# A change to a kernel

A Trainium2 kernel in raw Bass. Each change is traced through the code before it is run; then its result is given, and at the end why.

## The inputs

From the reference program:

~~~python
D_MODEL = 1024
BATCH = 1
SEQ = 512
DEPTH = 1
EPS = 1e-6
NEG_INF = -1e30
N_ATTN_HEADS = 8
ATTN_HEAD_DIM = 64
ATTN_V_DIM = 2 * ATTN_HEAD_DIM
QK_WIDTH = N_ATTN_HEADS * 2 * ATTN_HEAD_DIM
ATTN_WIDTH = N_ATTN_HEADS * ATTN_V_DIM
ROT_DIM = ATTN_HEAD_DIM // 4
ROPE_THETA = 500000.0
Q_BLOCK = 128
POOL_WINDOWS = (2, 4, 8, 16)
N_POOL_GROUPS = len(POOL_WINDOWS)
POOL_WIDTH = D_MODEL
POOL_GROUP_DIM = POOL_WIDTH // N_POOL_GROUPS
IN_WIDTH = 2 * QK_WIDTH + ATTN_WIDTH + POOL_WIDTH
N_BRANCHES = 2
N_MOD = 6
PEER_HEADS = 8
N_KEYS = 128
N_EXPERTS = N_KEYS * N_KEYS
PEER_QUERY_DIM = 256
PEER_HALF = PEER_QUERY_DIM // 2
PEER_TOPK = 16
PEER_TOKEN_BLOCK = 128
kernel_name = "hybrid_pool_diffattn_peer_block"
_drawn_inputs = setup_inputs
def setup_inputs(seed: int = 0) -> dict:
    key = jax.random.key(seed)
    ks = jax.random.split(key, 26)
    f32 = jnp.float32
    D, L = D_MODEL, DEPTH
    def nrm(k, shape, scale):
        return jax.random.normal(k, shape, f32) * scale
    return {
        'x': nrm(ks[0], (BATCH, SEQ, D), 1.0),
        'c': nrm(ks[1], (BATCH, D), 1.0),
        'positions': jax.random.randint(ks[2], (BATCH, 1), 0, 4096, jnp.int32) + jnp.arange(SEQ, dtype=jnp.int32)[None, :],
        'norm_mix_gain': 1.0 + nrm(ks[3], (L, D), 0.05),
        'norm_ffn_gain': 1.0 + nrm(ks[4], (L, D), 0.05),
        'w_ada': nrm(ks[5], (L, D, N_MOD * D), D ** -0.5),
        'b_ada': nrm(ks[6], (L, N_MOD * D), 0.02),
        'w_in': nrm(ks[7], (L, D, IN_WIDTH), D ** -0.5),
        'w_gate': nrm(ks[8], (L, D, N_BRANCHES * D), D ** -0.5),
        'b_gate': nrm(ks[9], (L, N_BRANCHES * D), 0.02),
        'pool_w': nrm(ks[10], (L, N_POOL_GROUPS, POOL_GROUP_DIM, POOL_GROUP_DIM), POOL_GROUP_DIM ** -0.5),
        'pool_scale': 1.0 + nrm(ks[11], (L, POOL_WIDTH), 0.1),
        'lambda_q1': nrm(ks[12], (L, ATTN_HEAD_DIM), 0.1),
        'lambda_k1': nrm(ks[13], (L, ATTN_HEAD_DIM), 0.1),
        'lambda_q2': nrm(ks[14], (L, ATTN_HEAD_DIM), 0.1),
        'lambda_k2': nrm(ks[15], (L, ATTN_HEAD_DIM), 0.1),
        'attn_subln_gain': 1.0 + nrm(ks[16], (L, ATTN_WIDTH), 0.05),
        'w_branch_pool': nrm(ks[17], (L, POOL_WIDTH, D), POOL_WIDTH ** -0.5),
        'w_branch_attn': nrm(ks[18], (L, ATTN_WIDTH, D), ATTN_WIDTH ** -0.5),
        'w_out': nrm(ks[19], (L, D, D), D ** -0.5),
        'peer_w_query': nrm(ks[20], (L, D, PEER_HEADS * PEER_QUERY_DIM), D ** -0.5),
        'peer_sub_keys': nrm(ks[21], (L, 2, N_KEYS, PEER_HALF), PEER_HALF ** -0.5),
        'peer_down': nrm(ks[22], (L, N_EXPERTS, D), D ** -0.5),
        'peer_up': nrm(ks[23], (L, N_EXPERTS, D), 0.3),
        'final_norm_gain': 1.0 + nrm(ks[24], (D,), 0.05),
    }
def setup_inputs(seed=0):
    import zlib
    import numpy as np
    out = dict(_drawn_inputs(seed))
    spreads = {}
    factors = {'b_gate': 8.0,
     'lambda_q1': 3.389,
     'lambda_q2': 8.0,
     'lambda_k2': 3.013,
     'attn_subln_gain': 3.405,
     'norm_ffn_gain': 3.048}
    for name, (base, spread) in spreads.items():
        noise = np.random.default_rng([zlib.crc32(name.encode()), seed]).standard_normal(out[name].shape)
        drawn = base * np.exp(spread * noise) if base else spread * noise
        out[name] = __import__('jax').numpy.asarray(drawn.astype(out[name].dtype))
    for name, factor in factors.items():
        out[name] = (out[name] * factor).astype(out[name].dtype)
    return out
~~~

## The kernel

This version passes the check below. Parts that the changes do not touch are left out, as marked.

~~~python
import concourse.bass as bass
from concourse import mybir
from contextlib import ExitStack
import itertools
import numpy as np
P = 128
D = 1024
S = 512
KT = D // P
TB = S // P
CH = 256
HEADS = 8
HD = 64
# ... lines 14 to 17 left out
PH = 8
# ... lines 19 to 21 left out
GB = 2
# ... lines 23 to 25 left out
RING = 4
# ... lines 27 to 32 left out
STEP_DOTS = 2
# ... lines 34 to 42 stand in the diff
MAGIC = 12582912.0
# ... lines 44 to 46 left out
C_W = 401 + 128
# ... lines 48 to 54 stand in the diff
        if s == "q":
            plan += [(t, c) for c in range(4) for t in ("q", "k", "v")]
        elif s not in ("k", "v"):
            plan += [(s, c) for c in range(n)]
    return plan
CHUNKS = chunk_plan()
FIRST = {s: CHUNKS.index((s, 0)) for s, _ in STAGES}
ADA_LATE = {("xp", 1): 1, ("xp", 2): 1, ("xp", 3): 1, ("branchP", 0): 1, ("branchP", 1): 1, ("branchP", 2): 1,
            ("branchP", 3): 2, ("gateB", 0): 2, ("gateB", 1): 2, ("gateB", 2): 2, ("gateB", 3): 2}
def stream_plan():
    order = [("ada", j, r) for j in range(2) for r in range(4)]
    late = [("ada", j, r) for j in range(2, 6) for r in range(4)]
    for n, item in enumerate(CHUNKS):
        order.append(("w", n))
        for _ in range(ADA_LATE.get(item, 0)):
            order.append(late.pop(0))
    assert not late
    return order
# ... lines 73 to 82 stand in the diff
UNITS = [(h, qb) for h in range(HEADS) for qb in range(TB)]
UNIT_AT = {12 * c + s: 8 * c + n for c in range(4) for n, s in enumerate(PAIR_SLOTS[c])}
TURN_AT = {12 * (c - 1) + s: 4 * c + r for c in range(4) for r, s in enumerate((4, 7, 10, 13))}
POST_AT = 47
# ... lines 87 to 90 left out
def quads_before(i):
# ... lines 92 to 119 stand in the diff
TILE_AT = {(k, i): n for n, (k, i, _) in enumerate(TILES)}
def bank_plan():
    banks, at = [], {"wide": 0, "woven": 0}
    for kind, _, _ in TILES:
# ... lines 124 to 126 left out
    before = [max((m for m in range(n) if banks[m] == banks[n]), default=None) for n in range(len(banks))]
# ... lines 128 to 131 left out
    who = TILES[n][2]
    return who, sum(1 for t in TILES[:n + 1] if t[2] == who)
def layer(nc, consts, chans, rows, xT_d, pos_d, subk_d, ada_d, wdram, downT, down, up, x1d, gated, out):
# ... lines 135 to 137 left out
    with ExitStack() as ctx:
        def sem(name):
            return ctx.enter_context(nc.semaphore(name))
# ... lines 141 to 143 left out
        def place(name, shape, dt, kb):
            lead = int(kb * 1024) - base
            with ExitStack() as tmp:
                if lead > 0:
                    tmp.enter_context(nc.sbuf_tensor(name + "_lead", [P, lead // 4], f32))
                t = tmp.enter_context(nc.sbuf_tensor(name, shape, dt))
            return t
        low = [0.25]
        def small(name, shape, dt=f32):
# ... lines 153 to 159 left out
        ones = small("ones", [P, P])
# ... lines 161 to 166 left out
        modc = small("modc", [P, 48])
        scaleA = small("scaleA", [P, KT])
        scaleF = small("scaleF", [P, KT])
        eps_t = small("eps_t", [P, 1])
        neglam = small("neglam", [P, 1])
        lamt = small("lamt", [P, 4])
# ... lines 173 to 185 left out
        whi = place("whi", [P, 2, KT, CH], f32r, 36)
        wlo = place("wlo", [P, 2, KT, CH], f32r, 52)
        hT_hi = place("hT_hi", [P, KT, S], f32r, 68)
        hT_lo = place("hT_lo", [P, KT, S], f32r, 84)
        xT = place("xT", [P, KT, S], f32, 100)
        r1_hi = place("r1_hi", [P, KT, S], f32r, 100)
        r1_lo = place("r1_lo", [P, KT, S], f32r, 116)
# ... lines 193 to 205 left out
        ya_hi = place("ya_hi", [P, KT, S], f32r, 132)
        ya_lo = place("ya_lo", [P, KT, S], f32r, 148)
# ... lines 208 to 210 left out
        sigB = place("sigB", [P, KT, S], f32, 148)
# ... lines 212 to 224 stand in the diff
        s_all = place("s_all", [P, PH, 2, 2, NKEYS], f32, 100)
        at = [116.0]
        def scratch(name, shape, dt=f32, upto=132):
# ... lines 228 to 259 left out
        x1stage = place("x1stage", [P, TB, D], f32, 180)
        x1tok = place("x1tok", [P, TB, D], f32, 12)
# ... lines 262 to 265 left out
        bank = ctx.enter_context(nc.psum_tensor("bank", [P, 8, S], f32))
# ... lines 267 to 269 left out
        xR_in = sem("xR_in")
# ... lines 271 to 273 left out
        hi_ready = sem("hi_ready")
        lo_ready = sem("lo_ready")
        tile_ready = sem("tile_ready")
        act_emptied = sem("act_emptied")
        dve_emptied = sem("dve_emptied")
# ... lines 279 to 282 left out
        ada_done = sem("ada_done")
# ... lines 284 to 290 stand in the diff
        sin_arg = sem("sin_arg")
# ... lines 292 to 308 left out
        sig_ready = sem("sig_ready")
        o_ready = sem("o_ready")
        x1sq_ready = sem("x1sq_ready")
        h2_ready = sem("h2_ready")
        s1_done = sem("s1_done")
# ... lines 314 to 320 stand in the diff
        idx_ready = sem("idx_ready")
# ... lines 322 to 324 left out
        stream_in = [sem(f"stream_in{n}") for n in range(RING)]
# ... lines 326 to 346 left out
        def wait_emptied(eng, kind, index):
            who, n = emptied(kind, index)
            eng.wait_ge(act_emptied if who == "act" else dve_emptied, n)
        def raw_arrived(eng, n):
# ... lines 351 to 359 stand in the diff
            sp.dma_start(chan[:, :], chans).then_inc(const_in, 16)
            sp.dma_start(xT[:, :, :], xT_d).then_inc(xT_in, 16)
            for n, item in enumerate(STREAM):
# ... lines 363 to 371 left out
                sp.dma_start(raw[:, n % RAW_SLOTS, :], src).then_inc(raw_in[n % RAW_SLOTS], 16)
                if n == 2:
# ... lines 374 to 391 stand in the diff
                src = downT[n] if n < ET else up[(n - ET) * P:(n - ET + 1) * P, :]
                sp.dma_start(stream[:, n % RING, :], src).then_inc(stream_in[n % RING], 16)
# ... lines 394 to 400 stand in the diff
                    sp.dma_start(gain_row[:, :], rows[:, 0:D]).then_inc(fin_in, 16)
            for tb in range(TB):
                sp.wait_ge(out_ready, tb + 1)
                sp.dma_start(out[(tb + GB) % TB], yrow[:, (tb + GB) % TB, :]).then_inc(out_stored, 16)
            sp.wait_ge(out_stored, 16 * TB)
        @block.tensor
        def _(pe):
# ... lines 408 to 414 left out
            def mean(rhs, b=6):
                for k in range(len(rhs)):
                    last = pe.matmul(bank[:, b, :], ones[:, :], rhs[k], start=(k == 0),
                                     stop=(k == len(rhs) - 1))
                last.then_inc(mean_ready, 1)
# ... lines 420 to 496 left out
            def woven(g):
# ... lines 498 to 505 left out
# ... lines 506 to 516 stand in the diff
                        last = pe.transpose(bank[:, BANK[t], j * P:(j + 1) * P],
                                            src[:, 4 * half + j, tb * P:(tb + 1) * P], ident)
                    last.then_inc(tile_ready, 1)
                    t += 1
                return t
            def score(t, u):
                c = u % 8
                free_bank(t)
                if u == 0:
                    pe.wait_ge(pos_in, 48)
                wait_emptied(pe, "queryB" if u >= 8 else "queryA", 2 * c + 1)
                for tb in range(2):
                    for m in range(2):
                        last = pe.matmul(bank[:, BANK[t], (2 * tb + m) * P:(2 * tb + m + 1) * P],
                                         q2T[:, c % 2, m, tb * P:(tb + 1) * P], subk[:, m, :],
                                         start=True, stop=True)
                last.then_inc(tile_ready, 1)
                return t + 1
            t = 0
# ... lines 536 to 545 stand in the diff
                            pe.wait_ge(ada_acc, 6)
# ... lines 547 to 571 stand in the diff
# ... lines 572 to 579 left out
                elif stage == "v":
                    for tb in range(TB):
# ... lines 582 to 587 left out
                        last.then_inc(tile_ready, 1)
                        t += 1
                else:
                    for m in range(2):
                        free_bank(t)
# ... lines 593 to 614 stand in the diff
# ... lines 615 to 663 left out
        def _(act):
            def whi_make(n):
                if n >= len(CHUNKS):
                    return
                raw_arrived(act, AT["w", n])
                if n >= 2:
                    w_done(act, n - 2)
                act.activation(whi[:, n % 2], raw_w(n), ACT.Copy).then_inc(hi_ready, 1)
            def tile(kind, i):
# ... lines 673 to 683 stand in the diff
            act.wait_ge(xT_in, 16)
# ... lines 685 to 691 stand in the diff
                act.activation(hT_hi[:, k, :], tmp1[:, k, :], ACT.Identity, bias=modc[:, k:k + 1])\
                   .then_inc(ahi_ready, 1)
# ... lines 694 to 777 left out
            def woven_end():
                for h in (HEADS - 2, HEADS - 1):
                    o_high(h)
                woven_tile("gateB", 7)
                act.drain()
                for m in range(2):
                    act.activation(sigB[:, 4 * m:4 * m + 4, :], sigB[:, 4 * m:4 * m + 4, :], ACT.Sigmoid)\
# ... lines 785 to 803 stand in the diff
                src = tile("score", u)
                if u >= 8:
                    act.wait_ge(s1_done, u - 7)
                act.activation(s_all[:, u % 8].rearrange("p a b c -> p (a b c)"), src, ACT.Copy)\
                   .then_inc(act_emptied, 1)
            for n, (stage, c) in enumerate(CHUNKS):
                if WOVEN <= n < WOVEN_END:
                    for j in range(4):
                        woven(4 * (n - WOVEN) - 12 + j)
# ... lines 813 to 819 stand in the diff
                    for m in range(2):
                        act.activation(xpT[:, 2 * c + m, PADW:], tile(stage, 2 * c + m), ACT.Copy)\
# ... lines 822 to 824 left out
                elif stage == "gateA":
                    for m in range(2):
# ... lines 827 to 829 left out
                        act.wait_ge(part_ready, 8 + i + 1)
                        act.activation(r1_hi[:, i, :], pool_y[:, i % 2, :], ACT.Copy).then_inc(ahi_ready, 1)
                elif stage == "pool":
                    for i in range(8):
# ... lines 834 to 872 stand in the diff
                dst = share[:, n, :] if n < GB else picked[:, n - GB, 2, :]
                act.activation(dst, dst, ACT.Exp).then_inc(exp_done, 1)
# ... lines 875 to 943 left out
        def _(dve):
# ... lines 945 to 968 left out
            def wlo_make(n):
# ... lines 970 to 972 left out
# ... lines 973 to 979 stand in the diff
                        dve.wait_ge(lo_ready, n)
                    wlo_make(n)
                    dve.drain()
                    dve.sem_inc(raw_free, 1)
                for _, j, r in itertools.takewhile(lambda item: item[0] == "ada", STREAM[AT["w", n] + 1:]):
                    if r == 0 and j == 3:
                        ada_finish(j - 1)
                    ada_chunk(j, r)
            def tile(kind, i):
                t = TILE_AT[kind, i]
                dve.wait_ge(tile_ready, t + 1)
                return bank[:, BANK[t], :]
            def inverse_root(n, dst=rms1[:, :]):
                dve.wait_ge(root_ready, n + 1)
                dve.reciprocal(dst, dst)
                dve.drain()
            def lo_part(dst, src, hi, count, scalar=None, op=ALU.add):
                dve.wait_ge(ahi_ready, count)
                if scalar is None:
                    ins = dve.tensor_tensor(dst, src, hi.bitcast(f32), ALU.subtract)
                else:
                    ins = dve.scalar_tensor_tensor(dst, src, scalar, hi.bitcast(f32), op, ALU.subtract)
                return ins.then_inc(alo_ready, 1)
# ... lines 1003 to 1017 left out
            for k in range(KT + 1):
                if k < KT:
                    dve.scalar_tensor_tensor(tmp1[:, k, :], xT[:, k, :], scaleA[:, k:k + 1], rms1[:, :],
# ... lines 1021 to 1027 stand in the diff
            dve.memset(pool_w[:, :, 0:PADW], 0.0)
            dve.drain()
            dve.sem_inc(pads, 1)
# ... lines 1031 to 1140 left out
            def woven(g):
# ... lines 1142 to 1155 left out
                    ada_finish(5)
# ... lines 1157 to 1162 stand in the diff
                        ada_finish(3)
# ... lines 1164 to 1167 left out
                    continue
# ... lines 1169 to 1175 stand in the diff
                if (stage, c) == ("xp", 1):
# ... lines 1177 to 1190 left out
                elif stage == "branchP":
                    for m in range(2):
                        i = 2 * c + m
                        src = tile(stage, i)
# ... lines 1195 to 1216 stand in the diff
                        for m in range(2):
                            src = tile("gaterow", m)
                            if m == 0:
# ... lines 1220 to 1253 stand in the diff
            def dots(count, upto=GB * P):
                for g in range(done[0], min(done[0] + count, upto)):
                    b, k, slot = g // P, g % P, down_slot[g]
                    dve.wait_ge(ring_in[slot], 16 * down_round[g])
                    dve.tensor_tensor_reduce(out=ring[slot][:, :], in0=ring[slot][:, :],
                                             in1=h2row[:, b, :], scale=1.0, scalar=0.0, op0=ALU.mult,
# ... lines 1260 to 1272 stand in the diff
                    credit[0] -= ROUTE_PER_DOT
                    dots(1, P)
# ... lines 1275 to 1303 left out
            def stage1(half, c, fill):
                wait_emptied(dve, "score", 8 * half + c)
                rows_ = [(tb, m) for tb in range(2) for m in range(2)]
                top16([top_v[:, tb, c, m] for tb, m in rows_], [top_i[:, tb, c, m] for tb, m in rows_],
                      [s_all[:, c, tb, m] for tb, m in rows_], fill)
                dve.sem_inc(s1_done, 1)
# ... lines 1310 to 1372 left out
            def softmax(n):
# ... lines 1374 to 1377 left out
                dve.reciprocal(expsum[:, n, :], expsum[:, n, :])
# ... lines 1379 to 1391 stand in the diff
                stage2(n, fill)
            dve.sem_inc(routes_done, 1)
# ... lines 1394 to 1465 left out
        def _(pool):
# ... lines 1467 to 1471 left out
            for n in POOL_CHUNKS:
# ... lines 1473 to 1475 left out
                pool.tensor_tensor(wlo[:, n % 2].rearrange("p a b -> p (a b)"),
                                   raw_w(n).rearrange("p a b -> p (a b)"),
                                   whi[:, n % 2].bitcast(f32).rearrange("p a b -> p (a b)"), ALU.subtract)\
# ... lines 1479 to 1489 stand in the diff
# ... lines 1490 to 1514 left out
def kernel(**inputs):
# ... lines 1516 to 1549 left out
    t = {k: nc.dram_tensor("in_" + k, v.shape, mybir.dt.from_np(v.dtype), kind="ExternalInput").ap()
         for k, v in arrays.items()}
# ... lines 1552 to 1558 stand in the diff
    return r.results[0]["out"].reshape(1, S, D)
~~~

## The check

Each version is built for the chip and then run in the instruction-level simulator with its race detector on. The run must end, and the outputs must be finite and agree with the reference within bounds. A version can fail by a data race, a semaphore race, a deadlock, NaN or inf, wrong values, a read of memory that it has not written, or a refusal by the build. The simulator fills memory that was never written with NaN and refuses most reads of bytes that still belong to an earlier tile.

## Change 1, to the kernel above

~~~diff
--- before.py
+++ after.py
@@ -34,9 +34,11 @@
 DOTS_PICK = 8
 LATE_DOTS = 205
 ROUTE_PER_WLO = 4.5
-POOLED = 10
+POOLED = 5
+OUT_FILL = (3.5, 5.0, 2.5)
 ROUTE_PER_DOT = 1.4
-HALF = {"queryA": 0, "queryB": 1}
+HALF = {"mixA": 0, "outA": 0, "mixB": 1, "queryA": 0, "outB": 1, "queryB": 1}
+QUERIES = {"queryA": 0, "queryB": 1}
 HT = S // 2
 NEG = -3.0e38
 MASKED = -1.0e30
@@ -48,7 +50,7 @@
 K_C, K_BADA, K_BGATE, K_PSCALE, K_GMIX, K_GFFN, K_SUBLN = 0, 8, 56, 72, 80, 88, 96
 K_W = 104
 STAGES = (("xp", 4), ("gateA", 4), ("pool", 1), ("branchP", 4), ("q", 4), ("k", 4), ("v", 4),
-          ("gateB", 4), ("branchA", 4), ("out", 4), ("queryA", 8), ("queryB", 8))
+          ("gateB", 4), ("mixA", 4), ("outA", 4), ("mixB", 4), ("queryA", 8), ("outB", 4), ("queryB", 8))
 def chunk_plan():
     plan = []
     for s, n in STAGES:
@@ -73,10 +75,10 @@
 STREAM = stream_plan()
 AT = {item: n for n, item in enumerate(STREAM)}
 RAW_SLOTS = 3
-POOL_CHUNKS = [0] + list(range(FIRST["queryA"], FIRST["queryA"] + POOLED))
+POOL_CHUNKS = [0, FIRST["mixB"] + 1] + list(range(FIRST["queryA"], FIRST["queryB"] + POOLED))
 POOL_ITEMS = [AT["w", n] for n in POOL_CHUNKS]
 WOVEN = FIRST["q"]
-WOVEN_END = FIRST["branchA"]
+WOVEN_END = FIRST["mixA"]
 SLOTS = range(-12, 4 * (WOVEN_END - WOVEN) - 12)
 PAIR_SLOTS = ((0, 1, 3, 4, 6, 7, 9, 10), (0, 1, 3, 4, 6, 7, 9, 10), (0, 1, 3, 4, 6, 7, 9, 10),
               (0, 1, 2, 3, 4, 5, 6, 7))
@@ -92,28 +94,28 @@
     return sum(1 for step in QUAD_STEP if step < i)
 def quads_at(i):
     return [q for q, step in enumerate(QUAD_STEP) if step == i]
-def score_before(s, c):
-    return (8 * HALF[s] + c - 1,)
+SCORE_AFTER = {("outB", 0): 7}
+SCORE_AFTER.update({(s, c): 8 * h + c - 1 for s, h in QUERIES.items() for c in range(1, PH)})
 def tile_plan():
     tiles = []
     for s, c in CHUNKS:
-        if (s, c) == ("out", 1):
+        if (s, c) == ("outA", 1):
             tiles += [("gaterow", n, "dve") for n in range(2)]
-        if (s, c) == ("out", 3):
-            tiles += [("x1tok", 2 * n, "act") for n in range(4)]
         if (s, c) == ("queryA", 1):
-            tiles += [("x1tok", 2 * n + 1, "act") for n in range(4)]
-        if (s, c) == ("queryA", 4):
+            tiles += [("x1tok", n, "act") for n in range(4)]
+        if (s, c) == ("queryA", 3):
             tiles += [("h2tok", n, "act") for n in range(2 * GB)]
+        if (s, c) == ("queryB", 0):
+            tiles += [("x1tok", n, "act") for n in range(4, 8)]
         if s == "pool":
             tiles += [(s, n, "dve") for n in range(8)]
         elif s == "v":
             tiles += [(s, c * TB + tb, "act") for tb in range(TB)]
         else:
-            who = "dve" if s in ("branchP", "branchA", "out") else "act"
+            who = "dve" if s in ("branchP", "mixA", "mixB", "outA", "outB") else "act"
             tiles += [(s, 2 * c + n, who) for n in range(2)]
-        if s in HALF and (s, c) != ("queryA", 0):
-            tiles.append(("score",) + score_before(s, c) + ("act",))
+        if (s, c) in SCORE_AFTER:
+            tiles.append(("score", SCORE_AFTER[s, c], "act"))
     tiles.append(("score", 15, "act"))
     return tiles
 TILES = tile_plan()
@@ -212,13 +214,14 @@
         tmp1 = place("tmp1", [P, KT, S], f32, 164)
         xpT = place("xpT", [P, KT, PADW + S], f32, 164)
         o_tok = place("o_tok", [P, TB, D], f32, 164)
-        xR = place("xR", [P, KT, S], f32, 164)
-        sq2 = place("sq2", [P, 2, S], f32, 164)
+        xR = [place(f"xR{h}", [P, KT, HT], f32, 172 - 8 * h) for h in range(2)]
+        sq2 = [place(f"sq2_{h}", [P, 2, HT], f32, 172 - 8 * h) for h in range(2)]
         mergedP = place("mergedP", [P, KT, S], f32, 181)
         acc_ada = place("acc_ada", [P, 2, D], f32, 197)
         rms1 = place("rms1", [P, S], f32, 205)
-        tmpo = place("tmpo", [P, KT, S], f32, 132)
-        x1T = place("x1T", [P, KT, S], f32, 132)
+        rms2 = place("rms2", [P, HT], f32, 203)
+        tmpo = [place(f"tmpo{h}", [P, KT, HT], f32, 140 - 8 * h) for h in range(2)]
+        x1T = [place(f"x1T{h}", [P, KT, HT], f32, 140 - 8 * h) for h in range(2)]
         h2T = place("h2T", [P, KT, S], f32, 148)
         q2T = place("q2T", [P, 2, 2, HT], f32, 176)
         wmat = place("wmat", [P, ET, DT], f32, 12)
@@ -284,7 +287,6 @@
         sq_ready = sem("sq_ready")
         mean_ready = sem("mean_ready")
         root_ready = sem("root_ready")
-        root_used = sem("root_used")
         part_ready = sem("part_ready")
         ahi_ready = sem("ahi_ready")
         alo_ready = sem("alo_ready")
@@ -314,7 +316,7 @@
         routes_done = sem("routes_done")
         qraw_free = sem("qraw_free")
         pads = sem("pads")
-        x1_stored = sem("x1_stored")
+        x1_stored = [sem("x1a_stored"), sem("x1b_stored")]
         gate_stored = sem("gate_stored")
         logit_ready = sem("logit_ready")
         exp_done = sem("exp_done")
@@ -351,9 +353,11 @@
             eng.wait_ge(raw_in[n % RAW_SLOTS], 16 * (n // RAW_SLOTS + 1))
         def raw_w(n):
             return raw[:, AT["w", n] % RAW_SLOTS, :].rearrange("p (k n) -> p k n", k=KT)
-        N_OP = dict(norm1=0, pooled=8, ya=16, o=24, merged=32, norm2=40)
-        QUERY = FIRST["queryA"]
-        N_MEAN = dict(norm1=0, norm2=1)
+        N_OP = dict(norm1=0, pooled=8, ya=16, o=24, mergedA=32)
+        HI_NORM2, HI_MERGED = (40, 56), (32, 48)
+        LO_NORM2 = (42, 56)
+        LO_MERGED = ([32 + i for i in range(KT)], [40 + i if i < 2 else 48 + i for i in range(KT)])
+        PART_MERGED, PART_NORM2 = (16, 32), (24, 40)
         @block.sync
         def _(sp):
             sp.dma_start(cst[:, :], consts).then_inc(const_in, 16)
@@ -374,18 +378,23 @@
                     sp.dma_start(pos_i[:, :], pos_d).then_inc(pos_in, 16)
                     sp.dma_start(subk[:, :, :], subk_d).then_inc(pos_in, 16)
                     sp.dma_start(lam_w[:, :, :], rows[:, 2 * D:2 * D + 4 * HD]).then_inc(pos_in, 16)
-                if item == ("w", FIRST["out"]):
+                if item == ("w", FIRST["outA"]):
                     sp.wait_ge(ada_done, 6)
                     sp.dma_start(bias_row[:, :], rows[:, D:2 * D]).then_inc(row_in, 16)
-                if item == ("w", QUERY + 4):
+                if item == ("w", FIRST["queryA"] + 1):
                     wait_emptied(sp, "gaterow", 1)
                     sp.dma_start(gated, bias_row[:, :]).then_inc(gate_stored, 16)
+                if item == ("w", FIRST["queryA"] + 7):
+                    wait_emptied(sp, "x1tok", 3)
+                    sp.dma_start(x1d[:, 0:2, :], x1stage[:, 0:2, :]).then_inc(x1_stored[0], 16)
+                if item == ("w", FIRST["queryB"] + 5):
                     wait_emptied(sp, "x1tok", 7)
-                    sp.dma_start(x1d, x1stage[:, :, :]).then_inc(x1_stored, 16)
-                if item == ("w", FIRST["branchA"] + 1):
+                    sp.dma_start(x1d[:, 2:4, :], x1stage[:, 2:4, :]).then_inc(x1_stored[1], 16)
+                if item == ("w", FIRST["mixA"] + 1):
                     sp.wait_ge(ahi_ready, N_OP["o"] + 8)
-                    sp.dma_start(xR[:, :, :], xT_d).then_inc(xR_in, 16)
-            sp.wait_ge(ahi_ready, N_OP["norm2"] + 2 * KT)
+                    for h in range(2):
+                        sp.dma_start(xR[h][:, :, :], xT_d[:, :, h * HT:(h + 1) * HT]).then_inc(xR_in, 16)
+            sp.wait_ge(ahi_ready, HI_NORM2[1] + KT)
             for n in range(2 * ET):
                 if n >= RING:
                     sp.wait_ge(tile_used, n - RING + 1)
@@ -394,7 +403,8 @@
                 if n == 2:
                     wait_emptied(sp, "score", 15)
                 if n == ET + 64:
-                    sp.wait_ge(x1_stored, 16)
+                    sp.wait_ge(x1_stored[0], 16)
+                    sp.wait_ge(x1_stored[1], 16)
                     sp.wait_ge(gate_stored, 16)
                     sp.dma_start(x1tok[:, :, :], x1d).then_inc(fin_in, 16)
                     sp.dma_start(gate_fin[:, :], gated).then_inc(fin_in, 16)
@@ -506,11 +516,12 @@
                 if POST_AT + 2 <= g:
                     for h in range(2):
                         o_columns(2 * (g - POST_AT - 2) + h)
-            def norm2_mean():
-                pe.wait_ge(x1sq_ready, 1)
-                mean([sq2[:, 0, :]])
-            def tokens_first(t, src, numbers):
-                for n in numbers:
+            def norm2_mean(h):
+                pe.wait_ge(x1sq_ready, h + 1)
+                pe.matmul(bank[:, 6, 0:HT], ones[:, :], sq2[h][:, 0, :], start=True, stop=True)\
+                  .then_inc(mean_ready, 1)
+            def tokens_first(t, src):
+                for n in range(4):
                     tb, half = n // 2, n % 2
                     free_bank(t)
                     for j in range(4):
@@ -536,10 +547,10 @@
             for n, (stage, c) in enumerate(CHUNKS):
                 if n in ada_before:
                     ada_columns(ada_before[n], sum(1 for g in UNIT_AT if g + PV_AFTER < 4 * (n - WOVEN) - 12))
-                if stage == "branchA" and c == 0:
+                if stage == "mixA" and c == 0:
                     for h in range(2 * (SLOTS[-1] - POST_AT - 1), HEADS):
                         o_columns(h)
-                if (stage, c) == ("out", 1):
+                if (stage, c) == ("outA", 1):
                     for m in range(2):
                         free_bank(t)
                         if m == 0:
@@ -547,25 +558,25 @@
                         pe.matmul(bank[:, BANK[t], :], ones[:, :], acc_ada[:, 1, m * S:(m + 1) * S],
                                   start=True, stop=True).then_inc(tile_ready, 1)
                         t += 1
-                if (stage, c) == ("out", 3):
-                    wait_emptied(pe, "out", 3)
-                    t = tokens_first(t, x1T, range(0, 8, 2))
-                if (stage, c) == ("queryA", 0):
-                    norm2_mean()
                 if (stage, c) == ("queryA", 1):
-                    t = tokens_first(t, x1T, range(1, 8, 2))
-                if (stage, c) == ("queryA", 4):
+                    t = tokens_first(t, x1T[0])
+                if (stage, c) == ("queryA", 3):
                     pe.wait_ge(h2_ready, KT)
-                    t = tokens_first(t, h2T, range(2 * GB))
+                    t = tokens_first(t, h2T)
+                if (stage, c) == ("queryB", 0):
+                    norm2_mean(1)
+                    t = tokens_first(t, x1T[1])
                 if c == 0:
-                    ready = {"pool": "pooled", "branchP": "ya",
-                             "out": "merged"}.get(stage)
+                    ready = {"pool": "pooled", "branchP": "ya"}.get(stage)
                     if ready:
                         pe.wait_ge(alo_ready, N_OP[ready] + 8)
+                    if stage == "outB":
+                        pe.wait_ge(alo_ready, LO_MERGED[1][KT - 1] + 1)
                 pe.wait_ge(hi_ready, n + 1)
                 pe.wait_ge(lo_ready, n + 1)
                 wh, wl = whi[:, n % 2], wlo[:, n % 2]
-                ah, al = {"pool": (r1_hi, r1_lo), "branchP": (ya_hi, ya_lo), "branchA": (r1_hi, r1_lo)}.get(stage, (hT_hi, hT_lo))
+                ah, al = {"pool": (r1_hi, r1_lo), "branchP": (ya_hi, ya_lo),
+                          "mixA": (r1_hi, r1_lo), "mixB": (r1_hi, r1_lo)}.get(stage, (hT_hi, hT_lo))
                 if stage == "pool":
                     for g in range(4):
                         for m in range(2):
@@ -593,22 +604,27 @@
                         for k in range(KT):
                             if WOVEN <= n < WOVEN_END and k % 4 == 0:
                                 woven(4 * (n - WOVEN) - 12 + 2 * m + k // 4)
-                            if stage == "branchA" and c == 0 and m == 0:
+                            first = c == 0 and m == 0
+                            if stage == "xp" and first:
+                                pe.wait_ge(alo_ready, N_OP["norm1"] + k + 1)
+                            if stage == "mixA" and first:
                                 pe.wait_ge(alo_ready, N_OP["o"] + k + 1)
-                            if stage == "xp" and c == 0 and m == 0:
-                                pe.wait_ge(alo_ready, N_OP["norm1"] + k + 1)
+                            if stage == "outA" and first:
+                                pe.wait_ge(alo_ready, LO_MERGED[0][k] + 1)
+                            if stage in QUERIES and first:
+                                pe.wait_ge(alo_ready, LO_NORM2[QUERIES[stage]] + k + 1)
                             toks = slice(0, S)
                             if stage in HALF:
                                 toks = slice(HALF[stage] * HT, (HALF[stage] + 1) * HT)
-                                if c == 0 and m == 0:
-                                    pe.wait_ge(alo_ready, N_OP["norm2"] + HALF[stage] * KT + k + 1)
                             last = mm3(bank[:, BANK[t], 0:toks.stop - toks.start], wh[:, k, m * P:(m + 1) * P],
                                        wl[:, k, m * P:(m + 1) * P], ah[:, k, toks], al[:, k, toks],
                                        k == 0, k == KT - 1)
                         last.then_inc(tile_ready, 1)
                         t += 1
-                    if stage in HALF and (stage, c) != ("queryA", 0):
-                        t = score(t, *score_before(stage, c))
+                        if (stage, c, m) == ("mixB", 0, 0):
+                            norm2_mean(0)
+                    if (stage, c) in SCORE_AFTER:
+                        t = score(t, SCORE_AFTER[stage, c])
             t = score(t, 15)
             def stream_tile(n):
                 pe.wait_ge(stream_in[n % RING], 16 * (n // RING + 1))
@@ -673,11 +689,9 @@
                 t = TILE_AT[kind, i]
                 act.wait_ge(tile_ready, t + 1)
                 return bank[:, BANK[t], :]
-            def root(n, scale):
+            def root(n, dst):
                 act.wait_ge(mean_ready, n + 1)
-                if n:
-                    act.wait_ge(root_used, 1)
-                act.activation(rms1[:, :], bank[:, 6, :], ACT.Sqrt, bias=eps_t[:, :], scale=scale)\
+                act.activation(dst, bank[:, 6, 0:dst.shape[1]], ACT.Sqrt, bias=eps_t[:, :], scale=1.0 / D)\
                    .then_inc(root_ready, 1)
             act.wait_ge(const_in, 32)
             act.activation(cact[:, :], chan[:, K_C:K_C + KT], ACT.Silu).then_inc(cact_ready, 1)
@@ -685,7 +699,7 @@
             for k in range(KT):
                 act.activation(sq1[:, k, :], xT[:, k, :], ACT.Square).then_inc(sq_ready, 1)
             act.wait_ge(ones_ready, 1)
-            root(0, 1.0 / D)
+            root(0, rms1[:, :])
             whi_make(0)
             for k in range(KT):
                 act.wait_ge(part_ready, k + 1)
@@ -785,19 +799,24 @@
                        .then_inc(sig_ready, 1)
             def x1_out(k):
                 src = tile("x1tok", k)
-                act.wait_ge(part_ready, 24)
+                act.wait_ge(part_ready, PART_MERGED[1] + KT)
                 act.activation(x1stage[:, k // 2, (k % 2) * S:(k % 2 + 1) * S], src, ACT.Copy)\
                    .then_inc(act_emptied, 1)
+            def merged_high(half, c):
+                for i in (2 * c, 2 * c + 1):
+                    act.wait_ge(part_ready, PART_MERGED[half] + i + 1)
+                    act.activation(hT_hi[:, i, half * HT:(half + 1) * HT], tmpo[half][:, i, :], ACT.Copy)\
+                       .then_inc(ahi_ready, 1)
             def h2_high(half):
                 toks = slice(half * HT, (half + 1) * HT)
                 for k in range(KT):
-                    act.wait_ge(part_ready, 24 + half * KT + k + 1)
+                    act.wait_ge(part_ready, PART_NORM2[half] + k + 1)
                     act.activation(hT_hi[:, k, toks], h2T[:, k, toks], ACT.Identity,
                                    bias=modc[:, 24 + k:25 + k]).then_inc(ahi_ready, 1)
             def h2_shift(half):
                 toks = slice(half * HT, (half + 1) * HT)
                 for k in range(KT):
-                    act.wait_ge(alo_ready, N_OP["norm2"] + half * KT + k + 1)
+                    act.wait_ge(alo_ready, LO_NORM2[half] + k + 1)
                     act.activation(h2T[:, k, toks], h2T[:, k, toks], ACT.Identity,
                                    bias=modc[:, 24 + k:25 + k]).then_inc(h2_ready, 1)
             def score_out(u):
@@ -813,7 +832,19 @@
                     continue
                 if n == WOVEN_END:
                     woven_end()
-                whi_make(n + 1)
+                if stage == "mixB" and c:
+                    if c == 1:
+                        h2_shift(0)
+                        whi_make(n + 2)
+                        merged_high(1, 1)
+                    elif c == 2:
+                        merged_high(1, 2)
+                    else:
+                        whi_make(n + 2)
+                        merged_high(1, 3)
+                    continue
+                if (stage, c) != ("queryA", 0):
+                    whi_make(n + 1)
                 if stage == "xp":
                     if c == 0:
                         act.wait_ge(pads, 1)
@@ -834,39 +865,44 @@
                         src = tile(stage, i)
                         act.activation(ya_hi[:, i, :], src, ACT.Identity, bias=0.0,
                                        scale=chan[:, K_PSCALE + i:K_PSCALE + i + 1]).then_inc(ahi_ready, 1)
-                elif stage == "branchA":
-                    for m in range(2):
-                        i = 2 * c + m
-                        act.wait_ge(part_ready, 16 + i + 1)
-                        act.activation(hT_hi[:, i, :], tmpo[:, i, :], ACT.Copy).then_inc(ahi_ready, 1)
-                elif stage == "out" and c == 3:
-                    for k in range(0, 8, 2):
+                elif stage == "mixA":
+                    merged_high(0, c)
+                elif (stage, c) == ("outA", 3):
+                    act.activation(lamt[:, 0:1], eps_t[:, :], ACT.Sqrt)
+                elif (stage, c) == ("mixB", 0):
+                    root(1, rms2[:, :])
+                    whi_make(n + 2)
+                    h2_high(0)
+                    merged_high(1, 0)
+                    whi_make(n + 3)
+                elif (stage, c) == ("outB", 0):
+                    score_out(7)
+                elif (stage, c) == ("outB", 3):
+                    act.activation(lamt[:, 0:1], eps_t[:, :], ACT.Sqrt)
+                    root(2, rms2[:, :])
+                    for k in range(4, 6):
                         x1_out(k)
-                    act.activation(lamt[:, 0:1], eps_t[:, :], ACT.Sqrt)
-                    root(N_MEAN["norm2"], 1.0 / D)
-                    h2_high(0)
-                elif stage in HALF:
+                    h2_high(1)
+                    for k in range(6, 8):
+                        x1_out(k)
+                elif stage in QUERIES:
+                    half = QUERIES[stage]
                     if (stage, c) == ("queryA", 1):
-                        for k in range(1, 8, 2):
+                        for k in range(4):
                             x1_out(k)
-                        h2_shift(0)
                     if (stage, c) == ("queryA", 3):
-                        h2_high(1)
-                    if (stage, c) == ("queryA", 5):
-                        h2_shift(1)
-                    if (stage, c) == ("queryA", 4):
                         for k in range(2 * GB):
-                            if k == 0:
-                                act.wait_ge(part_ready, 24 + 2 * KT)
                             act.activation(h2row[:, k // 2, (k % 2) * S:(k % 2 + 1) * S],
                                            tile("h2tok", k), ACT.Copy).then_inc(act_emptied, 1)
+                    if (stage, c) == ("queryB", 1):
+                        h2_shift(1)
                     for m in range(2):
-                        if c >= 2 or stage == "queryB":
-                            act.wait_ge(tile_ready, TILE_AT["score", 8 * HALF[stage] + c - 2] + 1)
+                        if c >= 2 or half:
+                            act.wait_ge(tile_ready, TILE_AT["score", 8 * half + c - 2] + 1)
                         act.activation(q2T[:, c % 2, m, :], tile(stage, 2 * c + m)[:, 0:HT], ACT.Copy)\
                            .then_inc(act_emptied, 1)
-                    if (stage, c) != ("queryA", 0):
-                        score_out(*score_before(stage, c))
+                    if (stage, c) in SCORE_AFTER:
+                        score_out(SCORE_AFTER[stage, c])
             score_out(15)
             def exponentials(n):
                 act.wait_ge(logit_ready, n + 1)
@@ -973,7 +1009,7 @@
                 dve.tensor_tensor(wlo[:, n % 2], raw_w(n), whi[:, n % 2].bitcast(f32), ALU.subtract)\
                    .then_inc(lo_ready, 1)
             def follow(n):
-                if QUERY <= n < QUERY + POOLED or n >= len(CHUNKS):
+                if n in POOL_CHUNKS[1:] or n >= len(CHUNKS):
                     return
                 if n not in POOL_CHUNKS:
                     if n - 1 in POOL_CHUNKS:
@@ -1021,7 +1057,6 @@
                                              ALU.mult, ALU.mult).then_inc(part_ready, 1)
                 if k:
                     lo_part(hT_lo[:, k - 1, :], tmp1[:, k - 1, :], hT_hi[:, k - 1, :], k, modc[:, k - 1:k])
-            dve.sem_inc(root_used, 1)
             follow(0)
             dve.drain()
             dve.memset(xpT[:, :, 0:PADW], 0.0)
@@ -1157,6 +1192,46 @@
                 if g > POST_AT + 1:
                     for h in range(2):
                         o_low(2 * (g - POST_AT - 2) + h)
+            def merge(half, c):
+                for i in (2 * c, 2 * c + 1):
+                    src = tile("mixB" if half else "mixA", i)[:, 0:HT]
+                    toks = slice(half * HT, (half + 1) * HT)
+                    if i % 4 == 0:
+                        dve.wait_ge(sig_ready, i // 4 + 1)
+                    dve.tensor_tensor(tmpo[half][:, i, :], src, sigB[:, i, toks], ALU.mult)\
+                       .then_inc(dve_emptied, 1)
+                    dve.drain()
+                    dve.tensor_tensor(tmpo[half][:, i, :], tmpo[half][:, i, :], mergedP[:, i, toks], ALU.add)\
+                       .then_inc(part_ready, 1)
+                    dve.drain()
+                for i in (2 * c, 2 * c + 1):
+                    toks = slice(half * HT, (half + 1) * HT)
+                    lo_part(hT_lo[:, i, toks], tmpo[half][:, i, :], hT_hi[:, i, toks], HI_MERGED[half] + i + 1)
+            def residual(half, c):
+                for i in (2 * c, 2 * c + 1):
+                    src = tile("outB" if half else "outA", i)[:, 0:HT]
+                    dve.scalar_tensor_tensor(x1T[half][:, i, :], src, modc[:, 16 + i:17 + i], xR[half][:, i, :],
+                                             ALU.mult, ALU.add).then_inc(dve_emptied, 1)
+                    dve.drain()
+                    dst = sq2[half][:, min(i, 1), :]
+                    dve.tensor_tensor(dst, x1T[half][:, i, :], x1T[half][:, i, :], ALU.mult)
+                    dve.drain()
+                    if i:
+                        dve.tensor_tensor(sq2[half][:, 0, :], sq2[half][:, 0, :], dst, ALU.add)
+                        dve.drain()
+                    if i == KT - 1:
+                        dve.sem_inc(x1sq_ready, 1)
+            def norm2_scale(half):
+                toks = slice(half * HT, (half + 1) * HT)
+                inverse_root(half + 1, rms2[:, :])
+                for k in range(KT):
+                    dve.scalar_tensor_tensor(h2T[:, k, toks], x1T[half][:, k, :], scaleF[:, k:k + 1],
+                                             rms2[:, :], ALU.mult, ALU.mult).then_inc(part_ready, 1)
+            def norm2_low(half):
+                toks = slice(half * HT, (half + 1) * HT)
+                for k in range(KT):
+                    lo_part(hT_lo[:, k, toks], h2T[:, k, toks], hT_hi[:, k, toks],
+                            HI_NORM2[half] + k + 1, modc[:, 24 + k:25 + k])
             for n, (stage, c) in enumerate(CHUNKS):
                 if WOVEN <= n < WOVEN_END:
                     if n == WOVEN:
@@ -1169,7 +1244,7 @@
                 if n == WOVEN_END:
                     for h in (HEADS - 2, HEADS - 1):
                         o_low(h)
-                if n < QUERY:
+                if n < FIRST["mixB"]:
                     follow(n + 1)
                 if (stage, c) == ("xp", 0):
                     rope_angle(0)
@@ -1195,22 +1270,11 @@
                         wait_emptied(dve, "gateA", i)
                         dve.tensor_tensor(mergedP[:, i, :], src, mergedP[:, i, :], ALU.mult)\
                            .then_inc(dve_emptied, 1)
-                elif stage == "branchA":
-                    for m in range(2):
-                        i = 2 * c + m
-                        src = tile(stage, i)
-                        if i % 4 == 0:
-                            dve.wait_ge(sig_ready, i // 4 + 1)
-                        dve.tensor_tensor(tmpo[:, i, :], src, sigB[:, i, :], ALU.mult)\
-                           .then_inc(dve_emptied, 1)
-                        dve.drain()
-                        dve.tensor_tensor(tmpo[:, i, :], tmpo[:, i, :], mergedP[:, i, :], ALU.add)\
-                           .then_inc(part_ready, 1)
-                        dve.drain()
-                        lo_part(hT_lo[:, i, :], tmpo[:, i, :], hT_hi[:, i, :], 32 + i + 1)
-                elif stage == "out":
+                elif stage == "mixA":
+                    merge(0, c)
+                elif stage == "outA":
                     if c == 0:
-                        dve.wait_ge(xR_in, 16)
+                        dve.wait_ge(xR_in, 32)
                         dve.scalar_tensor_tensor(scaleF[:, :], modc[:, 32:40], 1.0,
                                                  chan[:, K_GFFN:K_GFFN + KT], ALU.add, ALU.mult)
                     if c == 1:
@@ -1220,34 +1284,17 @@
                                 dve.wait_ge(row_in, 16)
                             dve.tensor_tensor(bias_row[:, m * S:(m + 1) * S], src, bias_row[:, m * S:(m + 1) * S],
                                               ALU.add).then_inc(dve_emptied, 1)
-                    for m in range(2):
-                        i = 2 * c + m
-                        src = tile(stage, i)
-                        dve.scalar_tensor_tensor(x1T[:, i, :], src, modc[:, 16 + i:17 + i], xR[:, i, :],
-                                                 ALU.mult, ALU.add).then_inc(dve_emptied, 1)
-                        dve.drain()
-                        dst = sq2[:, min(i, 1), :]
-                        dve.tensor_tensor(dst, x1T[:, i, :], x1T[:, i, :], ALU.mult)
-                        dve.drain()
-                        if i:
-                            dve.tensor_tensor(sq2[:, 0, :], sq2[:, 0, :], dst, ALU.add)
-                            dve.drain()
-                        if i == KT - 1:
-                            dve.sem_inc(x1sq_ready, 1)
-            def norm2(half):
-                toks = slice(half * HT, (half + 1) * HT)
-                if half == 0:
-                    dve.wait_ge(root_ready, N_MEAN["norm2"] + 1)
-                dve.reciprocal(rms1[:, toks], rms1[:, toks])
-                dve.drain()
-                for k in range(KT):
-                    dve.scalar_tensor_tensor(h2T[:, k, toks], x1T[:, k, toks], scaleF[:, k:k + 1],
-                                             rms1[:, toks], ALU.mult, ALU.mult).then_inc(part_ready, 1)
-                for k in range(KT):
-                    lo_part(hT_lo[:, k, toks], h2T[:, k, toks], hT_hi[:, k, toks],
-                            N_OP["norm2"] + half * KT + k + 1, modc[:, 24 + k:25 + k])
-            norm2(0)
-            norm2(1)
+                    residual(0, c)
+                elif (stage, c) == ("mixB", 0):
+                    norm2_scale(0)
+                    follow(n + 2)
+                    merge(1, 0)
+                    norm2_low(0)
+                    follow(n + 3)
+                elif stage == "mixB":
+                    merge(1, c)
+                elif stage == "queryA":
+                    break
             iota = cst[:, C_IOTA:C_IOTA + P]
             grid = [P, PH, TOPK, TOPK]
             done = [0]
@@ -1260,13 +1307,34 @@
                                              op1=ALU.add, accum_out=pre[:, b, k:k + 1]).then_inc(dot_done, 1)
                     done[0] = g + 1
             credit = [0.0]
-            split = [QUERY + POOLED, 0.0]
+            split = [FIRST["queryB"] + POOLED, 0.0]
+            outs = [2, 0.0]
             def fill_lows(us):
                 split[1] += us
                 if split[1] >= ROUTE_PER_WLO and split[0] < len(CHUNKS):
                     follow(split[0])
                     split[0] += 1
                     split[1] = 0.0
+            def out_step():
+                if outs[0] < 4:
+                    residual(1, outs[0])
+                else:
+                    norm2_scale(1)
+                    norm2_low(1)
+                outs[0] += 1
+                outs[1] = 0.0
+            def fill_outs(us):
+                if outs[0] > 4:
+                    fill_lows(us)
+                    return
+                outs[1] += us
+                if outs[1] >= OUT_FILL[outs[0] - 2]:
+                    out_step()
+            def fill_mixed(us):
+                if split[0] < len(CHUNKS):
+                    fill_lows(us)
+                else:
+                    fill(us)
             def fill(us):
                 credit[0] += us
                 while credit[0] >= ROUTE_PER_DOT:
@@ -1379,13 +1447,18 @@
                 dve.drain()
                 return dve.tensor_tensor(expo, expo, expsum[:, n, :].unsqueeze(2).broadcast_to([P, PH, TOPK]),
                                          ALU.mult)
-            for c in range(PH):
+            for c in range(PH - 1):
                 stage1(0, c, nothing)
-            stage2(0, fill_lows)
+            residual(1, 0)
+            stage1(0, PH - 1, nothing)
+            residual(1, 1)
+            stage2(0, fill_outs)
+            while outs[0] <= 4:
+                out_step()
+            stage2(1, fill_mixed)
             while split[0] < len(CHUNKS):
                 follow(split[0])
                 split[0] += 1
-            stage2(1, fill)
             for c in range(PH):
                 stage1(1, c, fill)
             for n in range(GB, TB):
@@ -1479,11 +1552,12 @@
                     .then_inc(lo_ready, 1)
                 pool.drain()
                 pool.sem_inc(qraw_free, 1)
-            pool.wait_ge(x1_stored, 16)
             for g in range(GB * P):
                 b, k = g // P, g % P
                 if k == 0:
                     pool.wait_ge(idx_ready, b + 1)
+                if g < RING:
+                    pool.wait_ge(x1_stored[g // 2], 16)
                 if down_prior[g] is not None:
                     pool.wait_ge(dot_done, down_prior[g] + 1)
                 elif down_slot[g] >= RING:
@@ -1552,7 +1626,8 @@
     gated = nc.dram_tensor("gated", (P, D), mybir.dt.float32, kind="Internal").ap()
     x1d = nc.dram_tensor("x1d", (P, TB, D), mybir.dt.float32, kind="Internal").ap()
     out = nc.dram_tensor("out", (TB, P, D), mybir.dt.float32, kind="ExternalOutput").ap()
-    wdram = {s: t["w_query" if s in HALF else "w_" + s] for s, _ in STAGES}
+    shared = {"mixA": "branchA", "mixB": "branchA", "outA": "out", "outB": "out", "queryA": "query", "queryB": "query"}
+    wdram = {s: t["w_" + shared.get(s, s)] for s, _ in STAGES}
     layer(nc, t["consts"], t["chans"], t["rows"], t["xT"], t["pos"], t["subk"], t["ada"], wdram,
           t["downT"], t["down"], t["up"], x1d, gated, out)
     r = run_bass_kernel_spmd(nc, [{"in_" + k: v for k, v in arrays.items()}], core_ids=[0])
~~~

### Trace

1. Hunks in order, no judgement yet.
- Constants: `POOLED` 10 to 5, `OUT_FILL`, `HALF` for six stages, `QUERIES`.
- `STAGES`: branchA/out become mixA, outA, mixB, outB. They run mixA, outA, mixB, queryA, outB, queryB, in half-token chunks.
- `POOL_CHUNKS` gains `FIRST["mixB"] + 1` and now runs from queryA through queryB 4. `WOVEN_END` changes.
- Score and tile plans: x1tok, h2tok and score tiles move.
- SBUF: xR, sq2, tmpo and x1T are split in halves; `rms2` is at 203.
- Semaphores: `root_used` goes and `x1_stored` is split in two. New base tables for `ahi_ready`, `alo_ready` and `part_ready`.
- SP: gate and x1d DMAs move; the xR DMA is split in two.
- PE: mean per half, tokens_first over four tiles, new alo waits, mixA/mixB read r1.
- ACT: `root` takes a destination, `merged_high`, a special mixB path, a queryA 0 exception for `whi_make`.
- DVE: `follow` condition, merge/residual/norm2 helpers, new route fills.
- Pool: the x1_stored wait moves inside the loop. Host: `wdram` map.

2. Memory. Does a new placement overlap live bytes?
- xR[0] takes 172–180 KiB, xR[1] 164–172. sq2[0] at 172 covers xR[0] columns 0 and 1. `residual` reads column i before it writes `sq2[half][:, min(i, 1), :]`, with a drain between. Closed.
- rms2 is [P,256] f32, 1 KiB, at 203–204, inside acc_ada (197–205). The last printed reader is the gaterow matmul at outA 1. `root(1, rms2)` waits for the mean of mixB 0, a later PE matmul, and the Trainium skill's TensorE page says matmuls complete in program order. Closed.
- h2T shares 148–164 with sigB. `norm2_scale(0)` writes columns 0–255 of each k; `merge(1, c)` still reads `sigB[:, i, toks]` in columns 256–511. Disjoint.
- x1stage 180–196 lies on mergedP 181–197. `x1_out` waits `PART_MERGED[1] + KT` = 40, after every half-1 merge. Closed.

3. part_ready. norm1 gives 8, gateA 16, mixA 24, `norm2_scale(0)` 32, `merge(1,*)` 40, `norm2_scale(1)` 48. `PART_MERGED, PART_NORM2 = (16, 32), (24, 40)` fits.

4. ahi_ready. After o it is 40 minus 8 = 32; merged A takes 33–40. ACT at mixB 0 issues `h2_high(0)` (41–48), then `merged_high(1, 0)` (49, 50), and the rest up to 56; `h2_high(1)` gives 57–64. `HI_NORM2, HI_MERGED = (40, 56), (32, 48)` fits.

5. alo_ready. merged A ends at 40. DVE at mixB 0 does `merge(1, 0)`: 41, 42; then `norm2_low(0)`: 43–50; merges 1–3: 51–56; `norm2_low(1)`: 57–64. `LO_NORM2 = (42, 56)` and `LO_MERGED[1]` (40, 41, 50..55 before the +1) agree.

6. Do DVE, ACT and PE wait in a ring at mixB 0? Let M be `FIRST["mixB"]`. PE runs M's m=0 tile, then `norm2_mean(0)`, which needs x1sq_ready 1 from `residual(0, 3)`, already behind DVE. ACT's `root(1, rms2)` follows, then `norm2_scale(0)`. ACT `whi_make(M+2)` needs PE to finish M, which needs no alo wait for mixB. DVE `follow(M+2)` needs that and lo_ready M+2 from Pool's chunk M+1, whose high part ACT made by the ordinary `whi_make(n + 1)`. No ring in the printed lines.

7. The high parts, one by one. At outA 3 the ordinary call `whi_make(n + 1)` makes M. At mixB 0:
- `if (stage, c) != ("queryA", 0): whi_make(n + 1)` makes M+1;
- after `root`, `whi_make(n + 2)` makes M+2;
- after `merged_high(1, 0)`, `whi_make(n + 3)` makes M+3.

Then at mixB 1, n = M+1: `h2_shift(0)` and `whi_make(n + 2)`, which is M+3 again. At mixB 2: nothing. At mixB 3, n = M+3: `whi_make(n + 2)` makes M+5, which is queryA 1. At queryA 0 (n = M+4) the call is skipped. At queryA 1 the call makes M+6.
So M+3 is made twice and M+4, queryA 0, never. Is an index offset by a skipped chunk? No: n comes from `enumerate(CHUNKS)` and the mixB branch uses it directly.

8. Does the second make stop at some wait? `whi_make` has `raw_arrived`, `w_done(act, n - 2)` and the activation. For M+3 both waits were already met by the first call, so neither blocks the second. It writes `whi[:, (M+3) % 2]` and increments hi_ready. The total then equals what a make of M+4 would give, so no later count is short and nothing hangs from it.

9. Who uses that slot at that time?
- DVE at mixB 0 ends with `follow(n + 3)`: `dve.tensor_tensor(wlo[:, n % 2], raw_w(n), whi[:, n % 2].bitcast(f32), ALU.subtract)` for M+3. It starts once the first make has brought hi_ready to M+4.
- PE chunk M+3 reads `wh` of the same slot after `hi_ready` M+4 and `lo_ready` M+4, both attainable without the second make.

What orders the second write after those reads? Its only printed ACT predecessor that waits for DVE is `h2_shift(0)`, up to `LO_NORM2[0] + 8` = 50. Count 50 is the last increment of `norm2_low(0)`, which stands before `follow(n + 3)` in DVE order. `w_done` for M+1 covers PE only through M+1. So neither the DVE subtraction of M+3 nor PE's matmuls of M+3 precede the ACT write by any wait. The values rewritten may be equal, yet the accesses are unordered: read against write on the same SBUF bytes.

10. The source of the second make. After `follow(M+3)` DVE does `dve.sem_inc(raw_free, 1)`, which frees the raw slot. With `RAW_SLOTS = 3` and no late ada items this far on, that slot next takes M+6 (queryA 2). ACT's second read of `raw_w(M+3)` is not a party to that release, so the DMA can overwrite bytes ACT still reads. SP's exact wait is left out; a release by ACT's second read is not visible in any printed increment. This is a second unordered pair, of lesser certainty.

11. What would the values be? For queryA 0 the slot (M+4) % 2 still holds M+2's high part. Pool computes `raw_w(n) - whi`, so, if the raw chunk M+4 has arrived, hi plus lo still sums to the weight, with the low part now large and rounded. That loses precision in the query and could disturb the top-16 picks. This effect comes after the unordered accesses.

12. Remaining places. In the route section, `split` starts at queryB 5, matching the Pool chunks that end at queryB 4; `follow(queryB+5)` waits lo_ready because n − 1 is a Pool chunk. `outs` starts at 2 after `residual(1, 0)` and `residual(1, 1)`; the `while outs[0] <= 4` loop completes residuals 2, 3 and the norm. No second fault appears there. On Pool, `x1_stored[g // 2]` for g below 4 covers both halves.

13. Weighing. The counts, aliases and waits of the split close. The ACT schedule of high parts does not: `whi_make(n + 2)` at mixB 1 repeats chunk M+3 and overwrites a weight slot with no order against the DVE and PE reads of that slot. The missing ordering exists on every schedule, while the altered precision of queryA 0 would only show later. The forecast is a data race on `whi`, with the raw slot a companion race and wrong values the alternative.

Verdict before the run: it fails with a data race (chance of passing: 4 in 100).

### Result

The version failed with a data race.

~~~text
RaceCondition: Single-core race (core 0)
WRITE(whi) without proper synchronization with prior op READ(whi) which is DVE instruction #532, but this WRITE is only synchronized with DVE instructions through #531.
Prior Instruction I-11238 : DVE TensorTensor wait:S[hi_ready]>=41 out=[dt.float32r@wlo_set:[[4096, 128], [1, 2048]]] in=[dt.float32@raw_set+2048:[[6144, 128], [1, 2048]], dt.float32@whi_set:[[4096, 128], [1, 2048]]] op=AluOpType.subtract  update:S[lo_ready]++1
Current Instruction I-8166 : ACT Activation wait:S[tile_ready]>=94 out=[dt.float32r@whi_set:[[4096, 128], [1, 2048]]] in=[dt.float32@raw_set+2048:[[6144, 128], [1, 2048]], 0, 1, 0] func=ActivationFunctionType.Copy  update:S[hi_ready]++1
~~~

## Trying a fix

Steps 7 and 9 found this: `hi_ready` 41 identifies chunk 40, M+3, read by DVE #532. ACT's write knows DVE only through #531 and is the repeated make at mixB 1. A repair must make M+4 once, after `merged_high(1, 1)` orders ACT behind `follow(n + 3)`.

~~~diff
--- before.py
+++ after.py
@@ -836,7 +836,7 @@
                     if c == 1:
                         h2_shift(0)
-                        whi_make(n + 2)
                         merged_high(1, 1)
                     elif c == 2:
+                        whi_make(n + 2)
                         merged_high(1, 2)
                     else:
~~~

Each chunk from M+1 to M+5 is now made once and in order. M+4 uses the other slot than M+3 and needs PE only through mixB 2, whose weights and banks do not depend on `merged_high(1, 2)`, so no ring appears. The wait inside `merged_high(1, 1)` also puts Pool's low part of M+4 behind DVE's `follow(M+3)`, keeping `lo_ready` ordered. The remaining risk is a later fault in the outB or route schedule that the early stop hid. Chance of passing: 82 in 100.

The patched version passed the check.

The run confirms that making M+4 at mixB 2 clears the race and that the check passes; the patched version was not run on a chip. The patch cures the fault and keeps the split. It gives up the chance of making M+4 before `merged_high(1, 1)`. "must make M+4 once, after `merged_high(1, 1)`" is false for `whi`: M+4 uses the other slot. The bank and Pool `lo_ready` claims guess at left-out lines.

## Why change 1 failed

The rule, from the message, is that a write must be ordered after another engine's earlier read of its bytes. Before the change each chunk was made once, and `w_done(act, n - 2)` protected the slot: PE's matmuls of n - 2 had waited for its low part, hence for the DVE or Pool read. For a repeat of the same chunk that wait covers only the uses of n - 2, not the reads of n itself.

On a chip (not run) the repeat rewrites the same bytes unless the raw slot was reloaded, and queryA 0 would use chunk 39's high part; with `mm3` left out, the resulting error cannot be sized.

The trace in hindsight. Step 7 decided it, finding chunk M+3 made twice and M+4 never; step 9 found the unordered DVE read. Step 9 has one false sentence: "Its only printed ACT predecessor that waits for DVE is `h2_shift(0)`". `h2_high(0)` and `merged_high(1, 0)` also wait for DVE, through `part_ready`; `h2_shift(0)` is the last such wait, so the conclusion stands. The message settles the DVE pair only. Step 10's raw-slot race rests on SP's left-out wait, and the PE pair and step 11's precision loss were not shown by a run. The patched version makes M+3 and M+4 once each, so steps 10 and 11 lose their cause there.

To carry over. When a change makes one engine run ahead in a two-slot buffer by hand-written offsets, list the chunk each call produces: every chunk once, since a repeat can fill the counter for a chunk never made.
